# A change to a kernel

A Trainium2 kernel in raw Bass. Each change is traced through the code before it is run; then its result is given, and at the end why.

## The inputs

From the reference program:

~~~python
D_MODEL = 1024
BATCH = 1
SEQ = 512
DEPTH = 2
D_RNN = 1024
RNN_BLOCKS = 16
RNN_BLOCK = D_RNN // RNN_BLOCKS
CONV_WIDTH = 4
LRU_C = 8.0
N_HEADS = 16
QK_NOPE = 64
QK_ROPE = 32
V_HEAD = 64
Q_LORA = 384
KV_LORA = 256
ROPE_THETA = 10000.0
Q_BLOCK = 128
D_MIX = N_HEADS * V_HEAD
IN_WIDTH = 2 * D_RNN + Q_LORA + KV_LORA + QK_ROPE + 2 * D_MIX
D_FF = 3 * D_MODEL
FFN_CONV_WIDTH = 3
ALPHA = (2 * DEPTH) ** 0.25
BETA = (8 * DEPTH) ** -0.25
EPS = 1e-6
NEG_INF = -1e30
HY_WIDTH = D_MODEL // 4
HY_GROUPS = 4
ATT_WIDTH = D_MODEL // 2
ATT_HEADS = 4
ATT_HEAD_DIM = ATT_WIDTH // (2 * ATT_HEADS)
POOL_WINDOWS = (2, 4, 8, 16)
POOL_WIDTH = D_MODEL - HY_WIDTH - ATT_WIDTH
POOL_GROUP = POOL_WIDTH // len(POOL_WINDOWS)
IN_WIDTH_2 = 3 * HY_WIDTH + 3 * ATT_WIDTH + POOL_WIDTH
ROPE_THETA_2 = 500000.0
ROPE_DIM = ATT_HEAD_DIM // 4
HY_EMB = 33
HY_BANDS = (HY_EMB - 1) // 2
HY_FILTER_HIDDEN = 64
HY_DECAY_TARGET = 1e-2
HY_FAST_DECAY = 0.3
HY_SLOW_DECAY = 1.5
HY_SHIFT = 0.0
def setup_inputs(seed=0):
    out = dict(first_inputs(seed))
    for name, value in second_inputs(seed + 1).items():
        if name != "x":
            out[name + "_2"] = value
    return out
def setup_inputs(seed=0):
    import zlib
    import numpy as np
    out = dict(_drawn_inputs(seed))
    spreads = {}
    factors = {'gx_b': 8.0,
     'ga_b': 27.099,
     'q_norm_g': 8.0,
     'kv_norm_g': 8.0,
     'ffn_conv_b': 3.672,
     'hy_conv_b_2': 3.948,
     'hy_fb1_2': 6.194,
     'hy_freq1_2': 5.392,
     'hy_fb2_2': 4.656,
     'hy_freq2_2': 5.101,
     'att_lq1_2': 7.924,
     'att_lk1_2': 5.522,
     'att_lk2_2': 11.13,
     'att_subln_g_2': 3.466,
     'pool_b_2': 7.706,
     'pool_scale_2': 4.454,
     'moe_bgc_2': 7.952,
     'moe_bgf_2': 25.298,
     'ple_bg_2': 26.165,
     'att_lq2_2': 4.401}
    for name, (base, spread) in spreads.items():
        noise = np.random.default_rng([zlib.crc32(name.encode()), seed]).standard_normal(out[name].shape)
        drawn = base * np.exp(spread * noise) if base else spread * noise
        out[name] = jnp.asarray(drawn.astype(out[name].dtype))
    for name, factor in factors.items():
        out[name] = (out[name] * factor).astype(out[name].dtype)
    return out
~~~

## The kernel

This version passes the check below. Parts that the changes do not touch are left out, as marked.

~~~python
from contextlib import ExitStack
from itertools import product
import numpy as np
import concourse.bass as bass
from concourse import mybir
F32 = mybir.dt.float32
F32R = mybir.dt.float32r
I32 = mybir.dt.int32
ALU = mybir.AluOpType
ACT = mybir.ActivationFunctionType
AXX = mybir.AxisListType.X
ds = bass.ds
P = 128
S = 512
D = 1024
DEPTH = 2
HEAD = 1
C8 = D // P
# ... lines 19 to 23 left out
FC = FF // P
# ... lines 25 to 68 left out
CST, NCST = columns([("ident", P), ("mask", P), ("invf", 1), ("sign", 1)])
class Count:
    def __init__(self, sem):
        self.sem, self.n, self.off = sem, 0, 0
# ... lines 73 to 98 left out
class Shared:
    def __init__(self, nc, mem, ps):
        self.ps = ps
        self.xh = mem.at("xh", 0, [P, C8, S], F32R)
# ... lines 103 to 108 left out
        self.ones_d = mem.at("ones_d", 207.25, [P, P])
        self.eps = mem.at("eps", 207.0625, [P, 4])
        self.tk = mem.at("tk_1", 207.125, [P, 6, 4])
# ... lines 112 to 115 left out
def split_unit(g, nc, sem, sh, slot, split_slot, n, apart=None):
# ... lines 117 to 161 left out
def three(nc, out, wh, wl, xh, xl, first, last, **kw):
    nc.tensor.matmul(out, wh, xh, start=first, stop=False, **kw)
    nc.tensor.matmul(out, wh, xl, start=False, stop=False, **kw)
    return nc.tensor.matmul(out, wl, xh, start=False, stop=last, **kw)
def unit_products(pe, nc, sem, sh, xh, xl, bank, n, parity, first=True, last=True, ready=None, order=range(8), apart=None):
    pe.wait_ge(sem["w_split"], n + 1)
    wh, wl = apart or (sh.wh[:, parity, :, :], sh.wl[:, parity, :, :])
    for k in order:
        if ready is not None and k in ready:
            pe.wait_ge(sem[ready[k][0]], ready[k][1])
        mm = three(nc, bank, wh[:, k, :], wl[:, k, :], xh[:, k, :], xl[:, k, :],
                   first and k == order[0], last and k == order[-1])
    mm.then_inc(sem["unit_done"], 1)
def two_units(pe, nc, sem, sh, xh, xl, banks, n, parity, ready, order=tuple(range(C8)), at_first=1):
    def high_rows(i, k):
        pe.wait_ge(sem["xh_ready"], ready + max(i + 1, at_first))
        if i == 0 and at_first > 1:
            pe.wait_ge(sem["xa_ready"], ready + at_first)
        for j in range(2):
            u = (parity + j) % 2
            nc.tensor.matmul(banks[j], sh.wh[:, u, k, :], xh[:, k, :], start=i == 0, stop=False, skip_group_check=True)
            nc.tensor.matmul(banks[j], sh.wl[:, u, k, :], xh[:, k, :], start=False, stop=False, skip_group_check=True)
    def low_rows(i, k):
        pe.wait_ge(sem["x_ready"], ready + i + 1)
        for j in range(2):
            u = (parity + j) % 2
            mm = nc.tensor.matmul(banks[j], sh.wh[:, u, k, :], xl[:, k, :], start=False, stop=i == C8 - 1, skip_group_check=True)
            if i == C8 - 1:
                mm.then_inc(sem["unit_done"], 1)
    pe.wait_ge(sem["w_split"], n + 2)
    for i, k in enumerate(order):
        high_rows(i, k)
        if i:
            low_rows(i - 1, order[i - 1])
    low_rows(C8 - 1, order[-1])
def counts(layer, per_layer):
# ... lines 198 to 204 stand in the diff
    ps_sum7, ps_sq7 = ps[:, 2, :], ps[:, 0, :]
    delta, square, var, std, rstd, part = (tk[:, n, :] for n in range(6))
    class Tensor:
        def first_mean(self, pe):
            pe.wait_ge(sem["z_ready"], z0 + 1)
            nc.tensor.matmul(ps_shift, ones_c, z[:, 0, :], start=True, stop=True).then_inc(sem["shift_mm"], 1)
        def sums(self, pe, filling=lambda step: None):
            def token_sums(out, src):
                for j in range(4):
                    mm = nc.tensor.matmul(out[:, j:j + 1], src[:, j * P:j * P + P], ones_d[:, 0:1], start=True, stop=True)
                return mm
            def every_channel(out, src):
                for j in range(4):
                    mm = nc.tensor.matmul(out[:, j * P:j * P + P], src[:, j:j + 1].to_broadcast([P, P]), ident, start=True, stop=True)
                return mm
            pe.wait_ge(sem["za_ready"], r + 1)
            token_sums(ps_sum, za).then_inc(sem["sum_part"], 1)
            filling(0)
            pe.wait_ge(sem["z_ready"], z0 + C8)
            token_sums(ps_sum7, z[:, C8 - 1, :]).then_inc(sem["sum_mm"], 1)
            pe.wait_ge(sem["sq_acc"], (r + 1) * (C8 - 2))
            token_sums(ps_sq, sqa).then_inc(sem["sqs_part"], 1)
            pe.wait_ge(sem["sq_part"], (r + 1) * C8)
            token_sums(ps_sq7, sqb[:, (C8 - 1) % 2, :]).then_inc(sem["sqs_mm"], 1)
            filling(1)
            pe.wait_ge(sem["delta_ready"], r + 1)
            every_channel(ps_delta, delta).then_inc(sem["delta_mm"], 1)
            pe.wait_ge(sem["rstd_there"], r + 1)
            every_channel(ps_rstd, rstd).then_inc(sem["rstd_mm"], 1)
            filling(2)
    class Vector:
        def before(self, dve, do, m):
            V = nc.vector
            if of_x:
# ... lines 239 to 241 left out
            dve.wait_ge(sem["t_ready"], t0 + m + 1)
            V.scalar_tensor_tensor(z[:, m, :], xl[:, m, :], ALPHA, ps_res, ALU.mult, ALU.add).then_inc(sem["t_taken"], 1)
            dve.wait_ge(sem["t_taken"], t0 + m + 1)
            if m >= 2:
                do(V.tensor_tensor(z[:, m, :], z[:, m, :], ps_shift, ALU.subtract))
        def add(self, dve, do, m, bank):
            V = nc.vector
            if of_x and m < 2:
                V.scalar_tensor_tensor(z[:, m, :], z[:, m, :], ALPHA, bank, ALU.mult, ALU.add).then_inc(sem["z_ready"], 1)
            else:
                V.tensor_tensor(z[:, m, :], z[:, m, :], bank, ALU.add).then_inc(sem["z_ready"], 1)
            dve.wait_ge(sem["z_ready"], z0 + m + 1)
            if m == 1:
                dve.wait_ge(sem["shift_mm"], r + 1)
                for k in range(2):
                    V.tensor_tensor(z[:, k, :], z[:, k, :], ps_shift, ALU.subtract).then_inc(sem["zs_ready"], 1)
                dve.wait_ge(sem["zs_ready"], 2 * (r + 1))
                do(V.tensor_tensor(za, z[:, 0, :], z[:, 1, :], ALU.add))
            elif m == 2:
                do(V.tensor_tensor(ps_acc, za, z[:, m, :], ALU.add))
            elif m == C8 - 2:
                V.tensor_tensor(za, z[:, m, :], ps_acc, ALU.add).then_inc(sem["za_ready"], 1)
            elif 2 < m < C8 - 2:
                do(V.tensor_tensor(ps_acc, z[:, m, :], ps_acc, ALU.add))
        def normalise(self, dve, do):
            V = nc.vector
            dve.wait_ge(sem["sum_part"], r + 1)
            do(V.tensor_copy(part, ps_sum[:, 0:4]))
            dve.wait_ge(sem["sum_mm"], r + 1)
            V.tensor_tensor(delta, part, ps_sum7[:, 0:4], ALU.add).then_inc(sem["delta_ready"], 1)
            do(V.tensor_tensor(ps_sum7[:, 4:8], part, ps_sum7[:, 0:4], ALU.add))
            dve.wait_ge(sem["delta_ready"], r + 1)
            do(V.tensor_tensor(square, delta, ps_sum7[:, 4:8], ALU.mult))
            dve.wait_ge(sem["sqs_part"], r + 1)
            do(V.tensor_tensor(square, ps_sq[:, 0:4], square, ALU.subtract))
            dve.wait_ge(sem["sqs_mm"], r + 1)
            V.tensor_tensor(var, square, ps_sq7[:, 0:4], ALU.add).then_inc(sem["var_ready"], 1)
            dve.wait_ge(sem["std_there"], r + 1)
            V.reciprocal(rstd, std).then_inc(sem["rstd_there"], 1)
            dve.wait_ge(sem["delta_mm"], r + 1)
            def centre(k):
                do(V.tensor_tensor(z[:, k, :], z[:, k, :], ps_delta, ALU.subtract))
            centre(0)
            centre(1)
# ... lines 286 to 291 stand in the diff
        def residual(self, act, m):
            if m:
                act.wait_ge(sem["t_taken"], t0 + m)
            nc.scalar.activation(ps_res, xh[:, m, :], ACT.Copy, scale=ALPHA).then_inc(sem["t_ready"], 1)
        def root_there(self, act):
            nc.scalar.activation(eps_copy, eps, ACT.Sqrt).then_inc(sem["sqrt_there"], 1)
        def squares(self, act, m):
            if m < 2:
                act.wait_ge(sem["zs_ready"], 2 * r + m + 1)
            else:
                act.wait_ge(sem["z_ready"], z0 + m + 1)
                act.wait_ge(sem["sq_acc"], r * (C8 - 2) + (m - 2 if m > 2 else 1))
            nc.scalar.activation(sqb[:, m % 2, :], z[:, m, :], ACT.Square).then_inc(sem["sq_part"], 1)
        def root(self, act):
            act.wait_ge(sem["var_ready"], r + 1)
            nc.scalar.activation(std, var, ACT.Sqrt, bias=eps).then_inc(sem["std_there"], 1)
# ... lines 308 to 314 stand in the diff
            if m:
                g.wait_ge(sem["sq_part"], r * C8 + m + 1)
            if m == 1:
                nc.gpsimd.tensor_tensor(sqa, sqb[:, 0, :], sqb[:, 1, :], ALU.add).then_inc(sem["sq_acc"], 1)
            if m > 1:
                g.wait_ge(sem["sq_acc"], r * (C8 - 2) + m - 1)
                nc.gpsimd.tensor_tensor(sqa, sqa, sqb[:, m % 2, :], ALU.add).then_inc(sem["sq_acc"], 1)
        def low_parts(self, g):
            for k in range(C8):
                g.wait_ge(sem["xa_ready"], x0 + k + 1)
                nc.gpsimd.tensor_tensor(xl[:, k, :], z[:, k, :], xh[:, k, :], ALU.subtract).then_inc(sem["x_ready"], 1)
    return Tensor(), Vector(), Scalar(), Pool()
def entry_sums(nc, sem, sh, r, x0, ident, ones_d, bias, shift_b, eps, sqb, sqa, tk):
    ps, z = sh.ps, sh.z
    ps_bias, ps_sums, ps_sq, ps_sq7, ps_delta = ps[:, 7, 256:256 + C8], ps[:, 1, 0:4 * C8], ps[:, 3, 0:4], ps[:, 2, 0:4], ps[:, 4, :]
    delta, square, var, std, rstd, part = (tk[:, n, :] for n in range(6))
    class Tensor:
        def mean_bias(self, pe):
            nc.tensor.matmul(ps_bias, ones_d, bias, start=True, stop=True).then_inc(sem["bias_mm"], 1)
        def sums(self, pe):
            def token_sums(out, src):
                for j in range(4):
                    mm = nc.tensor.matmul(out[:, j:j + 1], src[:, j * P:j * P + P], ones_d[:, 0:1], start=True, stop=True)
                return mm
            for k in range(C8):
                pe.wait_ge(sem["xa_ready"], x0 + k + 1)
                mm = token_sums(ps_sums[:, 4 * k:4 * k + 4], z[:, k, :])
            mm.then_inc(sem["sum_mm"], 1)
            pe.wait_ge(sem["sq_acc"], (r + 1) * (C8 - 2))
            token_sums(ps_sq, sqa).then_inc(sem["sqs_part"], 1)
            pe.wait_ge(sem["sq_part"], (r + 1) * C8)
            token_sums(ps_sq7, sqb[:, (C8 - 1) % 2, :]).then_inc(sem["sqs_mm"], 1)
            pe.wait_ge(sem["delta_ready"], r + 1)
            for j in range(4):
                nc.tensor.matmul(ps_delta[:, j * P:j * P + P], delta[:, j:j + 1].to_broadcast([P, P]), ident, start=True, stop=True)
    class Vector:
        def shift(self, dve, do):
            V = nc.vector
            dve.wait_ge(sem["bias_mm"], 1)
            do(V.reduce_sum(part[:, 0:1], ps_bias, AXX))
            do(V.tensor_scalar(shift_b, bias, part[:, 0:1], None, ALU.subtract))
# ... lines 356 to 367 left out
    class Scalar:
        def rows(self, act, gain, zn):
            def square(k):
                act.wait_ge(sem["xa_ready"], x0 + k + 1)
                if k >= 2:
                    act.wait_ge(sem["sq_acc"], r * (C8 - 2) + (k - 2 if k > 2 else 1))
                nc.scalar.activation(sqb[:, k % 2, :], z[:, k, :], ACT.Square).then_inc(sem["sq_part"], 1)
            for k in range(C8 + 1):
                if k < C8:
                    act.wait_ge(sem["zn_ready"], zn + k + 1)
                    nc.scalar.activation(z[:, k, :], z[:, k, :], ACT.Identity, scale=gain(k), bias=shift_b[:, k:k + 1]
                                         ).then_inc(sem["xa_ready"], 1)
                if k:
                    square(k - 1)
            act.wait_ge(sem["var_ready"], r + 1)
            nc.scalar.activation(std, var, ACT.Sqrt, bias=eps).then_inc(sem["std_there"], 1)
    class Pool:
        def add_squares(self, g):
            for m in range(1, C8 - 1):
                g.wait_ge(sem["sq_part"], r * C8 + m + 1)
                if m == 1:
                    nc.gpsimd.tensor_tensor(sqa, sqb[:, 0, :], sqb[:, 1, :], ALU.add).then_inc(sem["sq_acc"], 1)
                else:
                    g.wait_ge(sem["sq_acc"], r * (C8 - 2) + m - 1)
                    nc.gpsimd.tensor_tensor(sqa, sqa, sqb[:, m % 2, :], ALU.add).then_inc(sem["sq_acc"], 1)
    return Tensor(), Vector(), Scalar(), Pool()
def entry_norm(nc, sem, sh, ident, par, g0, b0, tk):
    ps, z, xh, xl = sh.ps, sh.z, sh.xh, sh.xl
    ps_delta, ps_rstd, rstd = ps[:, 4, :], ps[:, 5, :], tk[:, 4, :]
    def tensor(pe):
        for j in range(4):
            mm = nc.tensor.matmul(ps_rstd[:, j * P:j * P + P], rstd[:, j:j + 1].to_broadcast([P, P]), ident, start=True, stop=True)
        mm.then_inc(sem["in_rstd"], 1)
    def vector(dve, do):
        V = nc.vector
        for k in range(2):
            do(V.tensor_tensor(z[:, k, :], z[:, k, :], ps_delta, ALU.subtract))
# ... lines 405 to 417 stand in the diff
            g.wait_ge(sem["xa_ready"], k + 1)
            nc.gpsimd.tensor_tensor(xl[:, k, :], z[:, k, :], xh[:, k, :], ALU.subtract).then_inc(sem["x_ready"], 1)
    return tensor, vector, scalar, pool
LN_SEMS = ["z_ready", "sqrt_there", "xa_ready", "xh_ready", "x_ready"]
SHIFT_SEMS = ["shift_mm", "zs_ready", "t_ready", "t_taken", "sq_part", "sq_acc", "za_ready", "sum_part", "sum_mm", "sqs_part", "sqs_mm", "delta_ready", "var_ready",
              "std_there", "rstd_there", "delta_mm", "rstd_mm", "zn_ready"]
STREAM_SEMS = [f"w_in{j}" for j in range(RAW)] + ["w_turn", "w_hi", "w_split", "unit_done"]
def reduce_angle(dve, nc, step, r, ang, n):
    step.step(dve, nc.vector.tensor_scalar(n, ang, 1.0 / TWO_PI, MAGIC, ALU.mult, ALU.add))
    step.step(dve, nc.vector.tensor_scalar(n, n, -MAGIC, None, ALU.add))
    step.step(dve, nc.vector.scalar_tensor_tensor(r, n, -PI2_A, ang, ALU.mult, ALU.add))
    step.step(dve, nc.vector.scalar_tensor_tensor(r, n, -PI2_B, r, ALU.mult, ALU.add))
    step.step(dve, nc.vector.scalar_tensor_tensor(r, n, -PI2_C, r, ALU.mult, ALU.add))
    step.step(dve, nc.vector.tensor_scalar(r, r, PI_DOWN, -PI_DOWN, ALU.min, ALU.max))
def first_block(nc, mem, sh, d_x, d_pos, d_cst, d_w, d_gw, d_par, d_par2):
    with ExitStack() as ctx:
        ps, xh, xl = sh.ps, sh.xh, sh.xl
        at = mem.at
        qt = at("qt", 64, [P, 2, S])
        rt = at("rt", 68, [P, 2, S])
        kt = at("kt", 72, [P, 2, 2, S])
        hid_h = at("hid_h", 80, [P, FC, S], F32R)
        hid_l = at("hid_l", 128, [P, FC, S], F32R)
        gate_r = at("gate_r", 80, [P, C8, S])
        merged_h = at("merged_h", 80, [P, C8, S], F32R)
        rnn_in = at("rnn_in", 96, [P, C8, S])
        vals = at("vals", 112, [P, 4, D])
        merged_l = at("merged_l", 128, [P, C8, S], F32R)
        lat_h = at("lat_h", 144, [P, KVC + QC, S], F32R)
        lat_l = at("lat_l", 154, [P, KVC + QC, S], F32R)
        gw = at("gw", 64, [P, PAIRS, 2, 64])
        lat_sq = at("lat_sq", 166, [P, KVC + QC, S])
        av = at("av", 128, [P, PAIRS, S])
        m2a = at("m2a", 164, [P, EARLY, S])
# ... lines 452 to 465 left out
        cst, ones_d, eps, par2, tk, apart_next = sh.cst, sh.ones_d, sh.eps, sh.par2, sh.tk, sh.apart
# ... lines 467 to 470 left out
        sqb = at("sqb", 176, [P, 2, S])
        sqa = at("sqa", 180, [P, S])
        za = at("za", 182, [P, S])
        ones_c = at("ones_c", 203.1875, [P, P])
# ... lines 475 to 477 left out
        names = (STREAM_SEMS + SHIFT_SEMS + ["z_ready", "x_ready", "xa_ready", "xh_ready", "sqrt_there",
                 "gw_in", "par_in", "cst_in", "pos_in", "first_in0", "first_in1", "first_in2", "first_in3", "first_hi0", "first_hi1",
                 "first_xh", "first_xl", "consts", "x_in0", "x_in1", "x_in2", "x_in3",
                 "lat_evac", "x_tap", "conv_ready", "lat_sq", "lat_add", "lat_mm", "lat_std", "lat_rstd", "lat_scaled", "lat_high", "lat_ready",
                 "kpe_sum", "kpe_ready", "dve_step", "ang_ready", "sin_ready", "abs_ready", "expl_ready", "lru_ready", "half_ready",
                 "gate_mm", "gate_sig", "a_ready", "th_ready", "w1_ready", "m2_ready", "mu_ready", "g_ready", "rnn_done",
                 "v_mm", "v_ready", "q_mm", "k_mm", "qn_ready", "qr_ready", "k_ready", "s_mm", "nmax_ready", "p_ready",
                 "t_mm", "pt_ready", "pn_ready", "y_mm", "y_taken", "merged", "gb_sig", "ga_sig",
                 "ff_tap", "ff_conv", "ff_gelu", "ff_done", "bias_mm"])
        sem, sem_range = sems(nc, ctx, names)
        def chunk(t, k):
            return t[:, k, :] if isinstance(k, int) else t[:, ds(k, 1), :]
        def one(t, k):
            return t[:, k:k + 1] if isinstance(k, int) else t[:, ds(k, 1)]
        def col(layer, name, k=0):
            return one(pars[layer], k + PAR1[name][0])
        SCORE_BANK, SCORE_AT = (0, 0, 1, 2), (0, P, 0, 0)
        PB_AT = (7 * P, 8 * P, 4 * P, 0)
        PT_KEYS = (0, 4 * P, 7 * P, 9 * P)
        PT_DONE = ((4, 0, 4, (0,)), (3, 4, 3, (1,)), (5, 7, 3, (2, 3)))
        ORDER = (3, 2, 0, 1)
        def gate_unit(p, which):
            base = U_ATT + PER_PAIR * p
            return base + which + (1 if p < PAIRS - 1 else 0)
        def qk_unit(p):
            return U_ATT + PER_PAIR * (p - 1) if p else U_QK0
        def g_unit(m):
            return U_G + m + (1 if m >= EARLY else 0)
        def x_bank(m):
            return (U_X + m) % 4
        def v_bank(t):
            return (t + 2) % 4
        def g_bank(m):
            return (m + 2) % 4 if m < EARLY else (4, 3)[m - EARLY]
        def m2(p):
            return m2a[:, p, :] if p < EARLY else m2b[:, p - EARLY, :]
        ident = cst[:, CST["ident"][0]:CST["ident"][0] + P]
        mask = cst[:, CST["mask"][0]:CST["mask"][0] + P]
# ... lines 516 to 522 stand in the diff
        pos = at("pos", 196, [P, S], I32)
        with nc.Block() as block:
            @block.sync
            def _(sp):
                def load_rows(q):
                    sp.dma_start(sh.z[:, 2 * q:2 * q + 2, :], d_x[:, 2 * q:2 * q + 2, :]).then_inc(sem[f"x_in{q}"], 16)
                def load_first(j):
                    sp.dma_start(sh.ring[:, j, :], d_w[j:j + 1].rearrange("a p n -> p (a n)")).then_inc(sem[f"first_in{j}"], 16)
                load_rows(0)
                sp.wait_ge(sem["x_in0"], 16)
                load_rows(1)
                load_first(1)
                sp.wait_ge(sem["x_in1"], 16)
                load_rows(2)
                load_rows(3)
                sp.wait_ge(sem["x_in2"], 16)
                load_first(2)
                sp.dma_start(cst[:, :], d_cst).then_inc(sem["cst_in"], 16)
                sp.dma_start(pos[:, :], d_pos).then_inc(sem["pos_in"], 16)
                load_first(3)
                for layer in range(DEPTH):
                    sp.dma_start(pars[layer][:, :], d_par[layer:layer + 1].rearrange("a p n -> p (a n)")).then_inc(sem["par_in"], 16)
                for layer in range(DEPTH):
                    at = counts(layer, PER1)
                    gates_from = U_X // 2
                    if layer:
                        stream_units(sp, sem, sh.ring, d_w, 0, layer * U1, layer * U1 + gates_from)
                        sp.wait_ge(sem["x_ready"], at("x_ready", 0))
                    else:
                        sp.wait_ge(sem["first_xl"], C8)
                    sp.dma_start(gw[:, :, :, :], d_gw[layer * PAIRS:layer * PAIRS + PAIRS].rearrange("a p (k m) -> p a k m", m=64)
                                 ).then_inc(sem["gw_in"], 16)
                    stream_units(sp, sem, sh.ring, d_w, 0, layer * U1 + (gates_from if layer else 0), layer * U1 + U_DOWN + 3 * DOWN_PER)
                    if layer == DEPTH - 1:
# ... lines 557 to 563 left out
            def _(g):
                nc.gpsimd.memset(ones_d[:, :], 1.0 / D).then_inc(sem["consts"], 1)
                nc.gpsimd.memset(ones_c[:, :], 1.0 / P).then_inc(sem["consts"], 1)
                nc.gpsimd.memset(eps[:, 3:4], EPS1).then_inc(sem["consts"], 1)
                nc.gpsimd.memset(eps[:, 0:1], LN_EPS).then_inc(sem["consts"], 1)
                nc.gpsimd.memset(eps[:, 1:2], 1e-6).then_inc(sem["consts"], 1)
# ... lines 570 to 606 left out
            def _(pe):
                pe.sem_inc(sem["unit_done"], SPLIT)
                for layer in range(DEPTH):
                    at = counts(layer, PER1)
                    def unit(bank, n, parity, xh=sh.xh, xl=sh.xl, **kw):
                        unit_products(pe, nc, sem, sh, xh, xl, bank, at("w_split", n), parity, **kw)
                    if layer:
                        two_units(pe, nc, sem, sh, xh, xl, (ps[:, 0, :], ps[:, 1, :]), layer * U1, 0, at("x_ready", -C8))
# ... lines 615 to 621 left out
                    def latent_sums():
                        for n, k in enumerate((0, KVC)):
                            pe.wait_ge(sem["lat_add"], at("lat_add", n + 1))
                            nc.tensor.matmul(ps[:, 4 + n, :], ones_d[:, :], lat_sq[:, k, :], start=True, stop=True
# ... lines 626 to 680 left out
                    def half_gate(bank, n, half):
                        if half == 0:
                            pe.wait_ge(sem["w_split"], at("w_split", n + 1))
                        for k in range(4 * half, 4 * half + 4):
                            mm = three(nc, bank, sh.wh[:, n % 2, k, :], sh.wl[:, n % 2, k, :], xh[:, k, :], xl[:, k, :],
# ... lines 686 to 698 left out
                    def turn(h):
# ... lines 700 to 704 left out
                        for bank, first, _, keys in PT_DONE:
                            if bank == 5 and h >= 2 and h % 2 == 0:
                                pe.wait_ge(sem["y_taken"], at("y_taken", h // 2))
                            for j in keys:
                                for b in range(j, 4):
                                    to = PT_KEYS[j] - first * P + (b - j) * P
                                    mm = nc.tensor.transpose(ps[:, bank, to:to + P], pb[:, h % 2, PB_AT[b] + j * P:PB_AT[b] + j * P + P], ident)
# ... lines 712 to 796 left out
                    two_units(pe, nc, sem, sh, xh, xl, (ps[:, 0, :], ps[:, 1, :]), at("w_split", U_UP), U_UP % 2, at("x_ready", 0))
# ... lines 798 to 820 left out
            def _(act):
# ... lines 822 to 824 left out
                for k in range(C8):
                    act.wait_ge(sem[f"x_in{k // 2}"], 16)
                    nc.scalar.activation(xh[:, k, :], sh.z[:, k, :], ACT.Copy).then_inc(sem["first_xh"], 1)
# ... lines 828 to 830 left out
                for layer in range(DEPTH):
                    at = counts(layer, PER1)
                    act.wait_ge(sem["abs_ready"], at("abs_ready", 1))
                    nc.scalar.activation(lru[:, 1, :], lru[:, 0, :], ACT.Exp, scale=-1.0).then_inc(sem["expl_ready"], 1)
# ... lines 835 to 844 left out
                    def rnn_gates(p):
# ... lines 846 to 851 left out
                        nc.scalar.activation(tx[upper, i, :], ps[upper, 6, :], ACT.Tanh, scale=0.5, bias=x_bias[upper, :])
                        act.wait_ge(sem["gate_mm"], at("gate_mm", 2 * p + 2))
                        nc.scalar.activation(tx[lower, i, :], ps[lower, 7, :], ACT.Tanh, scale=0.5, bias=x_bias[lower, :]
# ... lines 855 to 857 left out
                        nc.scalar.activation(ta[upper, i, :], ps[lower, 6, :], ACT.Tanh, scale=0.5, bias=a_bias[lower, :])
                        nc.scalar.activation(ta[lower, i, :], ps[upper, 7, :], ACT.Tanh, scale=0.5, bias=a_bias[upper, :]
                                             ).then_inc(sem["gate_sig"], 1)
                        act.wait_ge(sem["gate_sig"], at("gate_sig", 2 * p + 2))
                        nc.scalar.activation(av[:, p, :], ta[:, i, :], ACT.Exp, scale=lru[:, 5, p:p + 1], bias=lru[:, 5, p:p + 1]
                                             ).then_inc(sem["a_ready"], 1)
                        act.wait_ge(sem["a_ready"], at("a_ready", 2 * p + 1))
                        nc.scalar.activation(ta[:, i, :], ta[:, i, :], ACT.Tanh, scale=lru[:, 4, p:p + 1], bias=lru[:, 4, p:p + 1]
                                             ).then_inc(sem["th_ready"], 1)
                        nc.scalar.activation(m2(p), av[:, p, :], ACT.Square).then_inc(sem["a_ready"], 1)
                    for m in range(C8):
                        act.wait_ge(sem["unit_done"], at("unit_done", SPLIT + U_X + m + 1))
                        nc.scalar.activation(rnn_in[:, m, :], ps[:, x_bank(m), :], ACT.Identity, scale=col(layer, "conv_w", 3 * C8 + m),
                                             bias=col(layer, "conv_b", m)).then_inc(sem["x_tap"], 1)
                        if m == 0:
                            for n, (bank, width) in enumerate(((4, KVC * P), (5, QC * P))):
                                act.wait_ge(sem["lat_mm"], at("lat_mm", n + 1))
                                nc.scalar.activation(stat[:, n, :], ps[:, bank, :], ACT.Sqrt, scale=float(D) / width,
                                                     bias=eps[:, 3:4]).then_inc(sem["lat_std"], 1)
# ... lines 877 to 897 left out
                    def evac_q(h, bank):
# ... lines 899 to 902 left out
                        nc.scalar.activation(qt[0:64, h % 2, :], ps[0:64, bank, :], ACT.Copy, scale=SCALE1).then_inc(sem["qn_ready"], 1)
# ... lines 904 to 907 left out
                    def expo(h):
                        for i, b in enumerate(ORDER):
                            act.wait_ge(sem["nmax_ready"], at("nmax_ready", 4 * h + (i + 1 if i < 2 else 4)))
                            n, c = (b + 1) * P, h % 4 * 4 + b
                            nc.scalar.activation(pb[:, h % 2, PB_AT[b]:PB_AT[b] + n], ps[:, SCORE_BANK[b], SCORE_AT[b]:SCORE_AT[b] + n],
                                                 ACT.Exp, bias=small[:, 1, c:c + 1], accum_out=small[:, 2, c:c + 1]
# ... lines 914 to 931 left out
                    for p in range(PAIRS):
# ... lines 933 to 943 left out
                        nc.scalar.activation(tb[:, :], ps[:, 6, :], ACT.Tanh, scale=0.5).then_inc(sem["gb_sig"], 1)
                        evac_pt(h + 1)
                        act.wait_ge(sem["unit_done"], at("unit_done", SPLIT + gate_unit(p, 1) + 1))
                        nc.scalar.activation(tga[:, :], ps[:, 7, :], ACT.Tanh, scale=0.5).then_inc(sem["ga_sig"], 1)
# ... lines 948 to 957 left out
                    with act.Fori(0, FC // 4) as i:
                        for j in range(4):
                            f = i * 4 + j
                            act.wait_ge(sem["ff_done"], at("ff_done", HEAD + (f - 1 if j else f)))
                            for half in range(2):
                                act.wait_ge(sem["unit_done"], at("unit_done", SPLIT + f * 2 + (U_UP + half + 1)))
                                nc.scalar.activation(taps[:, j % 2, half, :], ps[:, 2 * j + half, :], ACT.Identity,
                                                     scale=col(layer, "ffw", f + (2 * 2 * FC + half * FC)),
                                                     bias=col(layer, "ffb", f + half * FC)).then_inc(sem["ff_tap"], 1)
# ... lines 967 to 979 left out
            def _(dve):
# ... lines 981 to 986 left out
                for k in range(C8):
                    dve.wait_ge(sem["first_xh"], k + 1)
                    nc.vector.tensor_tensor(xl[:, k, :], sh.z[:, k, :], xh[:, k, :], ALU.subtract).then_inc(sem["first_xl"], 1)
# ... lines 990 to 1003 left out
                for layer in range(DEPTH):
                    at = counts(layer, PER1)
                    V = nc.vector
                    par = pars[layer]
# ... lines 1008 to 1011 left out
                    lam = par[:, PAR1["lam"][0]:PAR1["lam"][0] + C8]
# ... lines 1013 to 1015 left out
                    g0 = PAR1["gx_b"][0]
                    V.tensor_scalar(half_b[:, :], par[:, g0:g0 + 2 * C8], 0.5, None, ALU.mult).then_inc(sem["half_ready"], 1)
# ... lines 1018 to 1180 left out
                    def residual(norm, u0, per_tile, shift=None):
                        for m in range(C8):
                            if shift is not None and m == 4:
                                shift(dve, do)
# ... lines 1185 to 1210 left out
                    residual(norms[2 * layer + 1][1], U_DOWN, DOWN_PER, entry[1].shift if layer == DEPTH - 1 else None)
# ... lines 1212 to 1244 left out
PAR2, NPAR2 = columns([("hw", 9 * HYC), ("hb", 3 * HYC), ("fb1", 1), ("fr1", 1), ("fb2", 1), ("fr2", 1),
                       ("bias", HYC), ("lq1", 1), ("lq2", 1), ("lk1", 1), ("lk2", 1), ("lam0", 1), ("lam1", 1),
# ... lines 1247 to 1249 left out
CST2, NCST2 = columns([("ident", P), ("out_g", C8), ("out_b", C8)])
# ... lines 1251 to 1259 left out
PER2 = {"w_split": U2, "unit_done": U2, "z_ready": C8, "x_ready": 2 * C8, "xa_ready": 2 * C8, "xh_ready": 2 * C8, "par_in2": 16, "tab_in": 32,
# ... lines 1261 to 1277 left out
def second_block(nc, mem, sh, sems_before, d_cst, d_tab, d_w, first_unit, d_par, d_p, d_pw, d_rt, d_eu, d_ed, xrows, yrows, out):
    with ExitStack() as ctx:
        ps, z, xh, xl = sh.ps, sh.z, sh.xh, sh.xl
# ... lines 1281 to 1322 left out
        apart, par, ones_d, eps, tk1 = sh.apart, sh.par2, sh.ones_d, sh.eps, sh.tk
# ... lines 1324 to 1340 left out
        tk = at_("tk", 192, [P, 5, 4])
# ... lines 1342 to 1359 left out
        ones_c = at_("ones_c2", 206.25, [P, P])
        sqb = at_("sqb2", 148, [P, 2, S])
        sqa = at_("sqa2", 152, [P, S])
        za = at_("za2", 154, [P, S])
        names = (STREAM_SEMS + LN_SEMS + SHIFT_SEMS + ["par_in2", "cst_in2", "tab_in", "trig_in", "p_in", "proj_evac2", "cos_done", "ot_taken", "hy_tap",
# ... lines 1365 to 1373 left out
                 "tk_mean", "tk_sq", "tk_std", "tk_rstd", "tk_norm", "tk_last", "xt_mm", "pg_sig", "pp_done", "pt_hi", "pt_lo", "pq_mm", "pq_evac", "stored", "in_rstd", "in_rows", "consts"])
        sem, sem_range = sems(nc, ctx, names)
        def chunk(t, k):
            return t[:, k, :] if isinstance(k, int) else t[:, ds(k, 1), :]
        def col(name, k=0, n=1, rows=P):
            at_ = PAR2[name][0] + k
            return par[0:rows, at_:at_ + n]
# ... lines 1381 to 1383 left out
        ident = con("ident")
# ... lines 1385 to 1406 left out
        entry = entry_norm(nc, sem, sh, sh.cst[:, 0:P], par, PAR2["in_g"][0], PAR2["in_b"][0], tk1)
        norms = [shifted_norm(nc, sem, sh, layer, (1 + layer) * C8, (1 + 2 * layer) * C8, layer * C8, ident, ones_c[:, :], ones_d[:, :],
                              eps[:, 0:1], eps[:, 2:3], lambda k: col("ln1_g", k), lambda k: col("ln1_b", k),
                              sqb, sqa[:, :], za[:, :], tk1, False) for layer in range(DEPTH)]
        nc.all_engine_barrier(sems_to_clear=range(min(sem_range.start, sems_before.start), max(sem_range.stop, sems_before.stop)))
        with nc.Block() as block:
            @block.sync
            def _(sp):
                for layer in range(DEPTH):
# ... lines 1416 to 1453 left out
                    if layer + 1 < DEPTH:
                        sp.dma_start(par[:, :], d_par[layer + 1:layer + 2].rearrange("a p n -> p (a n)")).then_inc(sem["par_in2"], 16)
# ... lines 1456 to 1472 left out
            def _(g):
# ... lines 1474 to 1477 left out
                nc.gpsimd.memset(ones_c[:, :], 1.0 / P).then_inc(sem["consts"], 1)
                for layer in range(DEPTH):
# ... lines 1480 to 1585 left out
                    for c in range(3):
                        g.wait_ge(sem["tk_rstd"], at("tk_rstd", c + 1))
                        nc.gpsimd.tensor_scalar(yg[:, 2 * c, :], yg[:, 2 * c, :], tk[:, 1, c:c + 1], tk[:, 4, c:c + 1], ALU.add, ALU.mult
                                                ).then_inc(sem["tk_norm"], 1)
                    if layer + 1 < DEPTH:
                        for i, k in enumerate(LAST_FIRST):
                            g.wait_ge(sem["xa_ready"], at("xa_ready", 2 * C8 + i // 2 * 2 + 2))
                            g.wait_ge(sem["xh_ready"], at("xh_ready", 2 * C8 + i + 1))
                            nc.gpsimd.tensor_tensor(xl[:, k, :], z[:, k, :], xh[:, k, :], ALU.subtract).then_inc(sem["x_ready"], 1)
# ... lines 1595 to 1601 left out
            def _(pe):
                pe.sem_inc(sem["unit_done"], SPLIT)
                for layer in range(DEPTH):
                    at = counts(layer, PER2)
                    T = nc.tensor
                    def unit(bank, n, parity, rh=xh, rl=xl, **kw):
# ... lines 1608 to 1612 left out
                    two_units(pe, nc, sem, sh, xh, xl, (ps[:, 6, :], ps[:, 7, :]), at("w_split", V_POOL), 0, at("x_ready", 0),
# ... lines 1614 to 1642 left out
                    for q in range(AC):
# ... lines 1644 to 1647 left out
                        for kk, t in [(kk, t) for t in range(4) for kk in range(2)] if q == 0 else product(range(2), range(4)):
# ... lines 1649 to 1651 left out
                            mm = three(nc, ps[:, t, :], xh[:, k, tok], xl[:, k, tok], flat(sh.wh, n, kk), flat(sh.wl, n, kk),
# ... lines 1653 to 1662 left out
                    def hyena_half(j, half):
# ... lines 1664 to 1667 left out
                        for k in range(4 * half, 4 * half + 4):
                            mm = three(nc, ps[:, 6 + j % 2, :], sh.wh[:, n % 2, k, :], sh.wl[:, n % 2, k, :], xh[:, k, :], xl[:, k, :],
# ... lines 1670 to 1672 left out
                    def values_out():
                        pe.wait_ge(sem["hy_v"], at("hy_v", HYC))
                        for c in range(HYC):
                            for t in range(4):
                                mm = T.transpose(ps[:, 6 + c, t * P:t * P + P], hy[:, 4 + c, tokens(t)], ident)
# ... lines 1678 to 1721 left out
                    def turn(n):
# ... lines 1723 to 1729 left out
                        for j in range(4):
                            mm = T.transpose(ps[:, 4, j * P:j * P + P], pexp[:, n % 2, 0, j * P:j * P + P], ident)
# ... lines 1732 to 1741 left out
                    def turn_out(h):
                        pe.wait_ge(sem["o_nrm"], at("o_nrm", h + 1))
                        pe.wait_ge(sem["at_ready"], at("at_ready", 4 * AHEADS if h == AHEADS - 1 else 4 * h + 7))
                        for b in range(4):
                            mm = T.transpose(ps[:, 4, b * P:b * P + P], osb[:, h % 2, b, :], ident)
# ... lines 1747 to 1837 left out
                    two_units(pe, nc, sem, sh, xh, xl, (ps[:, 0, :], ps[:, 1, :]), at("w_split", V_PLEG), V_PLEG % 2, at("x_ready", C8))
                    pe.wait_ge(sem["router_ready"], at("router_ready", 1))
                    pe.wait_ge(sem["xa_ready"], at("xa_ready", 2 * C8))
# ... lines 1841 to 1844 left out
                    def rows_out(n):
# ... lines 1846 to 1848 left out
                        for k in range(4):
                            mm = T.transpose(ps[:, 4 + half, k * P:k * P + P], z[:, half * 4 + k, t * P:t * P + P], ident)
# ... lines 1851 to 1880 left out
                    def turn_rows(j):
# ... lines 1882 to 1886 left out
                        for k in range(C8):
                            mm = T.transpose(ps[:, turn_bank(j) + k // 4, k % 4 * P:k % 4 * P + P], xg[:, j % 2, k * P:k * P + P], ident)
# ... lines 1889 to 1913 left out
                    def turn_hidden(j):
                        pe.wait_ge(sem["hact"], at("hact", j + 1))
                        for f in range(EC):
                            mm = T.transpose(ps[:, 4, f * P:f * P + P], hact[:, f * P:f * P + P], ident)
# ... lines 1918 to 1944 left out
                    for c in range(4):
# ... lines 1946 to 1949 left out
                        for k in range(C8):
                            mm = T.transpose(ps[:, 2 * c + k // 4, k % 4 * P:k % 4 * P + P], z[:, k, c * P:c * P + P], ident)
                        mm.then_inc(sem["zt_mm"], 1)
                    pe.wait_ge(sem["zt_taken"], at("zt_taken", 4))
                    for c in range(4):
# ... lines 1955 to 1958 left out
                        for i, k in enumerate(LAST_FIRST):
                            mm = T.transpose(ps[:, k, c * P:c * P + P], yg[:, 2 * c, k * P:k * P + P], ident)
# ... lines 1961 to 1963 left out
            def _(act):
                for layer in range(DEPTH):
# ... lines 1966 to 1974 left out
                    def hy_tile(j):
                        u = HY_ORDER[j]
                        act.wait_ge(sem["unit_done"], at("unit_done", SPLIT + hy_unit(j) + 1))
                        A(hy[:, u, :], ps[:, 6 + j % 2, :], ACT.Identity, scale=col("hw", 3 * HYC + u), bias=col("hb", u)
# ... lines 1979 to 1986 left out
                    for n in range(2 * AC):
                        act.wait_ge(sem["unit_done"], at("unit_done", SPLIT + V_QK + n + 1))
                        A(qk[:, n, :], ps[:, n % 4, :], ACT.Copy, scale=0.125 if n < AC else 1.0).then_inc(sem["proj_evac2"], 1)
# ... lines 1990 to 2019 left out
                    def expo(n):
# ... lines 2021 to 2023 left out
                        for c in range(2):
                            A(pexp[:, n % 2, c, :], ps[:, 2 * (n % 2) + c, :], ACT.Exp,
                              bias=small[:, n % 2, 2 + c:3 + c], accum_out=small[:, n % 2, 4 + c:5 + c]
# ... lines 2027 to 2032 left out
                    def head_out(n):
# ... lines 2034 to 2038 left out
                        A(osb[:, h % 2, b, :], ps[:, 5, 0:P], ACT.Copy, scale=r).then_inc(sem["o_sc"], 1)
                        unread = hid[:, 0, 0:P] if n > NORM_AT[-1] else spec[:, 0, 0:P]
                        A(unread, ps[:, 5, 0:P], ACT.Square, scale=r, accum_out=headv[:, h % 2, b:b + 1]
                          ).then_inc(sem["o_sq"], 1)
                        if b == 3:
                            act.wait_ge(sem["o_sq"], at("o_sq", n + 1))
                            A(headv[:, h % 2, 4:8], headv[:, h % 2, 0:4], ACT.Sqrt, scale=1.0 / P, bias=eps[:, 0:1]
                              ).then_inc(sem["o_std"], 1)
                        if n == 3:
                            act.wait_ge(sem["norm_mm"], at("norm_mm", 1))
                            A(lamt[:, 6:8], ps[:, 5, P:P + 2], ACT.Sqrt, bias=eps[:, 1:2]).then_inc(sem["norm_std"], 1)
# ... lines 2050 to 2076 left out
                    for m in range(C8):
# ... lines 2078 to 2080 left out
                        if m == 2:
                            act.wait_ge(sem["p_in"], at("p_in", 32))
                            A(early_ph[:, :, :], early_p[:, :, :], ACT.Copy, scale=0.5).then_inc(sem["pt_hi"], 1)
# ... lines 2084 to 2093 left out
                    A(pT_h[:, :, :], pT[:, :, :], ACT.Copy, scale=0.5).then_inc(sem["pt_hi"], 1)
# ... lines 2095 to 2104 left out
                    for m in range(C8):
# ... lines 2106 to 2109 left out
                        A(to, ps[:, m % 4, :], ACT.Tanh, scale=0.5, bias=half_b[:, m:m + 1]).then_inc(sem["pg_sig"], 1)
# ... lines 2111 to 2159 left out
                    A(eps[:, 2:3], eps[:, 0:1], ACT.Sqrt)
                    for c in range(4):
                        act.wait_ge(sem["tk_mean"], at("tk_mean", c + 1))
                        A(yg[:, 2 * c + 1, :], yg[:, 2 * c, :], ACT.Square, bias=tk[:, 1, c:c + 1], accum_out=tk[:, 2, c:c + 1]
                          ).then_inc(sem["tk_sq"], 1)
                        act.wait_ge(sem["tk_sq"], at("tk_sq", c + 1))
                        A(tk[:, 3, c:c + 1], tk[:, 2, c:c + 1], ACT.Sqrt, scale=1.0 / D, bias=eps[:, 0:1]).then_inc(sem["tk_std"], 1)
                    if layer + 1 < DEPTH:
                        act.wait_ge(sem["par_in2"], at("par_in2", 32))
                    for i, k in enumerate(LAST_FIRST):
                        if i % 4 == 0:
                            act.wait_ge(sem["xt_mm"], at("xt_mm", 7 + i // 4))
                        if layer + 1 < DEPTH:
                            g_, b_ = col("in_g", k), col("in_b", k)
                            if i % 2:
                                act.wait_ge(sem["xa_ready"], at("xa_ready", 2 * C8 + i))
                            A(xh[:, k, :], ps[:, k, :], ACT.Identity, scale=g_, bias=b_).then_inc(sem["xh_ready"], 1)
                        elif i % 2 == 0:
                            g_, b_ = con("out_g", k, 1), con("out_b", k, 1)
                            A(z[:, k, :], ps[:, k, :], ACT.Identity, scale=g_, bias=b_).then_inc(sem["xa_ready"], 1)
            @block.vector
            def _(dve):
                step = Count(sem["dve_step2"])
                dve.sem_inc(sem["z_ready"], C8)
                for layer in range(DEPTH):
# ... lines 2185 to 2333 left out
                    def hyena_out():
                        dve.wait_ge(sem["att_done"], at("att_done", AHEADS - 1))
                        dve.wait_ge(sem["unit_done"], at("unit_done", SPLIT + V_OUT))
                        for c in range(HYC):
                            do(V.tensor_scalar(tmp[:, c, :], hy[:, 4 + c, :], col("bias", c), None, ALU.mult))
# ... lines 2339 to 2387 left out
                    do(V.tensor_tensor(fold[:, :], ident[:, 0:20], ident[:, 32:52], ALU.add))
                    for g in (64, 96):
                        do(V.tensor_tensor(fold[:, :], fold[:, :], ident[:, g:g + 20], ALU.add))
# ... lines 2391 to 2456 left out
                    E = EXPERTS
# ... lines 2458 to 2477 left out
                    more, upto, shift = rsc[:, 3, 0:E], rsc[:, 3, E:2 * E], rsc[:, 3, 2 * E:3 * E]
# ... lines 2479 to 2482 left out
                    do(V.tensor_tensor(shift, upto, more, ALU.subtract))
                    do(V.scalar_tensor_tensor(shift, shift, float(P), con_rt("over"), ALU.mult, ALU.add))
                    rank = ps[:, 7, P:P + 4 * E].rearrange("p (t e) -> p t e", e=E)
                    where, far = by_expert(4), by_expert(5)
                    do(V.scalar_tensor_tensor(far, rank, float(P), shift.unsqueeze(1).to_broadcast([P, 4, E]), ALU.is_ge, ALU.mult))
# ... lines 2488 to 2577 left out
                    def pick_rows(c):
                        dve.wait_ge(sem["zt_mm"], at("zt_mm", c + 1))
                        dve.wait_ge(sem[f"yg_in{c}"], at(f"yg_in{c}", 16))
                        V.scalar_tensor_tensor(yg[:, 2 * c, :], yg[:, 2 * c, :], 1.0, ps[:, 2 * c:2 * c + 2, :].rearrange("p a b -> p (a b)"),
                                               ALU.mult, ALU.add, accum_out=tk[:, 0, c:c + 1]).then_inc(sem["zt_taken"], 1)
                        dve.wait_ge(sem["zt_taken"], at("zt_taken", c + 1))
                        V.tensor_scalar(tk[:, 1, c:c + 1], tk[:, 0, c:c + 1], -1.0 / D, None, ALU.mult).then_inc(sem["tk_mean"], 1)
                    def row_norm(c):
                        dve.wait_ge(sem["tk_std"], at("tk_std", c + 1))
                        V.reciprocal(tk[:, 4, c:c + 1], tk[:, 3, c:c + 1]).then_inc(sem["tk_rstd"], 1)
                        if c == 3:
                            dve.wait_ge(sem["tk_rstd"], at("tk_rstd", 4))
                            V.tensor_scalar(yg[:, 2 * c, :], yg[:, 2 * c, :], tk[:, 1, c:c + 1], tk[:, 4, c:c + 1], ALU.add, ALU.mult
# ... lines 2591 to 2598 left out
                    for i, k in enumerate(LAST_FIRST):
                        if i % 4 == (0 if layer + 1 < DEPTH else 1):
                            dve.wait_ge(sem["xt_mm"], at("xt_mm", 7 + i // 4))
                        if layer + 1 < DEPTH:
                            k = LAST_FIRST[i ^ 1]
                            if i % 2:
                                dve.wait_ge(sem["xh_ready"], at("xh_ready", 2 * C8 + i))
                            V.tensor_scalar(z[:, k, :], ps[:, k, :], col("in_g", k), col("in_b", k), ALU.mult, ALU.add
                                            ).then_inc(sem["xa_ready"], 1)
# ... lines 2608 to 2614 left out
        sh = Shared(nc, mem, ps)
# ... lines 2616 to 2631 left out
def _first_layout(a):
    out = {}
    w1, gw, par = [], [], []
    for l in range(DEPTH):
# ... lines 2636 to 2664 left out
        par.append(np.concatenate([own[n] if n in own else _cols(a[n][l]) for n in (
# ... lines 2666 to 2669 left out
    out["par1"] = np.stack(par)
# ... lines 2671 to 2686 left out
def _tables():
# ... lines 2688 to 2694 left out
    cst["ident"] = np.eye(P)
# ... lines 2696 to 2707 left out
    za = (wp[:, None] * bands[None, :]).astype(np.float64)
    cst["z"] = _rows(np.concatenate([tt[:, None], np.cos(za), -np.sin(za)], 1).T)
# ... lines 2710 to 2718 left out
def _second_layout(a):
# ... lines 2720 to 2724 left out
    w2, par, ple, expert_up, expert_down = [], [], [], [], []
    for l in range(DEPTH):
# ... lines 2727 to 2748 left out
        parts = {
# ... lines 2750 to 2752 left out
            "bias": _cols(a["hy_bias_2"][l]),
# ... lines 2754 to 2765 left out
        par.append(np.concatenate([parts[n] for n in PAR2], 1))
# ... lines 2767 to 2775 left out
    out["par2"] = np.stack(par)
# ... lines 2777 to 2796 left out
~~~

## The check

Each version is built for the chip and then run in the instruction-level simulator with its race detector on. The run must end, and the outputs must be finite and agree with the reference within bounds. A version can fail by a data race, a semaphore race, a deadlock, NaN or inf, wrong values, a read of memory that it has not written, or a refusal by the build. The simulator fills memory that was never written with NaN and refuses most reads of bytes that still belong to an earlier tile. The race detector takes semaphore waits and drains, with what follows from them, as order. Queue order serves between TensorE's matmuls and transposes, except in the row-tile case below; on another engine it does not order a compute instruction's write after an earlier compute instruction's read, whatever the distance. It also counts as data races, when nothing orders them, two engines on one PSUM bank and 32-partition quadrant, reads included; two matmuls from different row tiles of one tiling mode into one bank and quadrant; and two Pool instructions in which different Q7 cores both read or both write the same 16 partitions, the cores being counted from each operand's start partition. A wait on an engine's compute instruction covers its earlier compute instructions. Most reads of SBUF or PSUM bytes last written under another tensor's name are refused, padding included.

## Change 1, to the kernel above

~~~diff
--- before.py
+++ after.py
@@ -198,7 +198,7 @@
     def at(name, value):
         return value + layer * per_layer[name]
     return at
-def shifted_norm(nc, sem, sh, r, z0, x0, t0, ident, ones_c, ones_d, eps, eps_copy, gain, shift, sqb, sqa, za, tk, of_x):
+def shifted_norm(nc, sem, sh, r, z0, x0, t0, ident, ones_c, ones_d, eps, eps_copy, gain, shift, sqb, sqa, za, tk, of_x, own_first=True):
     ps, z, xh, xl = sh.ps, sh.z, sh.xh, sh.xl
     ps_shift, ps_res, ps_acc, ps_sum, ps_sq = ps[:, 4, :], ps[:, 5, :], ps[:, 6, :], ps[:, 7, :], ps[:, 4, :]
     ps_delta, ps_rstd = ps[:, 5, :], ps[:, 6, :]
@@ -286,6 +286,9 @@
             dve.wait_ge(sem["rstd_mm"], r + 1)
             for k in range(C8):
                 V.tensor_tensor(z[:, k, :], z[:, k, :], ps_rstd, ALU.mult).then_inc(sem["zn_ready"], 1)
+                if k == 0 and own_first:
+                    dve.wait_ge(sem["zn_ready"], r * C8 + 1)
+                    V.tensor_scalar(xh[:, 0, :], z[:, 0, :], gain(0), shift(0), ALU.mult, ALU.add).then_inc(sem["xh_ready"], 1)
                 if k + 2 < C8:
                     centre(k + 2)
     class Scalar:
@@ -308,7 +311,10 @@
         def normalise(self, act):
             for k in range(C8):
                 act.wait_ge(sem["zn_ready"], r * C8 + k + 1)
-                nc.scalar.activation(xh[:, k, :], z[:, k, :], ACT.Identity, scale=gain(k), bias=shift(k)).then_inc(sem["xh_ready"], 1)
+                if k == 0 and own_first:
+                    act.wait_ge(sem["xh_ready"], x0 + 1)
+                else:
+                    nc.scalar.activation(xh[:, k, :], z[:, k, :], ACT.Identity, scale=gain(k), bias=shift(k)).then_inc(sem["xh_ready"], 1)
                 nc.scalar.activation(z[:, k, :], z[:, k, :], ACT.Identity, scale=gain(k), bias=shift(k)).then_inc(sem["xa_ready"], 1)
     class Pool:
         def add_squares(self, g, m):
@@ -405,13 +411,19 @@
         dve.wait_ge(sem["in_rstd"], 1)
         for k in range(C8):
             V.tensor_tensor(z[:, k, :], z[:, k, :], ps_rstd, ALU.mult).then_inc(sem["in_rows"], 1)
+            if k == 0:
+                dve.wait_ge(sem["in_rows"], 1)
+                V.tensor_scalar(xh[:, 0, :], z[:, 0, :], par[:, g0:g0 + 1], par[:, b0:b0 + 1], ALU.mult, ALU.add).then_inc(sem["xh_ready"], 1)
             if k + 2 < C8:
                 do(V.tensor_tensor(z[:, k + 2, :], z[:, k + 2, :], ps_delta, ALU.subtract))
     def scalar(act):
         for k in range(C8):
             act.wait_ge(sem["in_rows"], k + 1)
             g, b = par[:, g0 + k:g0 + k + 1], par[:, b0 + k:b0 + k + 1]
-            nc.scalar.activation(xh[:, k, :], z[:, k, :], ACT.Identity, scale=g, bias=b).then_inc(sem["xh_ready"], 1)
+            if k == 0:
+                act.wait_ge(sem["xh_ready"], 1)
+            else:
+                nc.scalar.activation(xh[:, k, :], z[:, k, :], ACT.Identity, scale=g, bias=b).then_inc(sem["xh_ready"], 1)
             nc.scalar.activation(z[:, k, :], z[:, k, :], ACT.Identity, scale=g, bias=b).then_inc(sem["xa_ready"], 1)
     def pool(g):
         for k in range(C8):
@@ -516,7 +528,7 @@
         norms = [shifted_norm(nc, sem, sh, 2 * layer + n, (2 * layer + n) * C8, (2 * layer + n) * C8, layer * C8, ident, ones_c[:, :],
                               ones_d[:, :], eps[:, 3:4], eps[:, 2:3],
                               lambda k, layer=layer, n=n: col(layer, f"ln{n + 1}_g", k), lambda k, layer=layer, n=n: col(layer, f"ln{n + 1}_b", k),
-                              sqb, sqa[:, :], za[:, :], tk, n == 1) for layer in range(DEPTH) for n in range(2)]
+                              sqb, sqa[:, :], za[:, :], tk, n == 1, own_first=2 * layer + n < 2 * DEPTH - 1) for layer in range(DEPTH) for n in range(2)]
         ln2_b = PAR1["ln2_b"][0]
         entry = entry_sums(nc, sem, sh, 2 * DEPTH, (2 * DEPTH - 1) * C8, ident, ones_d[:, :], pars[DEPTH - 1][:, ln2_b:ln2_b + C8],
                            shift_b[:, :], eps[:, 0:1], sqb, sqa[:, :], tk)
~~~

### Trace

1. The hunks, in order.
 - The `shifted_norm` signature gains `own_first=True`.
 - Its `Vector.normalise` gains a wait on `zn_ready` and a `tensor_scalar` from z[:,0] to xh[:,0], which increments `xh_ready`.
 - Its `Scalar.normalise` replaces the k=0 activation into xh with a wait on `xh_ready` at x0+1. The in-place write of z stays.
 - `entry_norm` gets the same move, with `in_rows` at 1 and `xh_ready` at 1, and gain and bias from `par`.
 - The first block's norms pass `own_first=2 * layer + n < 2 * DEPTH - 1`. The second block's norms use the default. No buffer or bank is added.

2. Operands. `gain(0)` in the first block reaches `one(pars[layer], k + PAR1[name][0])`, a [P,1] slice, and `col("ln1_g", 0)` in the second is also [P,1]. The Trainium skill's page on scalar operands allows two pointer scalars of one dtype. The output is F32R, and the Vector engine already writes `xl[:, k, :]` beside it with `tensor_tensor`. The input z is SBUF and full height. All are legal.

3. Which norms move. With DEPTH=2, 2*layer+n is 0,1,2,3 and the comparison is against 3: True, True, True, False. Norm 3 is finished by `entry_sums.rows`, which never writes xh and produces no `xh_ready`. With False, Vector makes no stray increment there, so the exclusion fits.

4. Read after write on z[:,0]. For k=0 Vector multiplies z[:,0] and increments `zn_ready`. Before norm r the count is 8r, since each norm gives 8. The wait at `r * C8 + 1` therefore needs exactly this instruction. For r=2 it is 17. In `entry_norm`, `in_rows` starts at 0 after the clear and the wait is 1. Both reads are closed by a semaphore, one of the cures that the skill's Vector page names for a same-engine read after write.

5. Does ScalarE overwrite z[:,0] while Vector reads it? ScalarE waits for `zn_ready` 8r+1, then for `xh_ready` x0+1, and only then activates z in place. The x0+1 increment sits on Vector's `tensor_scalar` itself, so the read is complete.

6. `xh_ready` counts in the first block. Norm 0: x0=0, Vector gives 1, ScalarE's k=1 gives 2, k=4 gives 5, k=7 gives 8. Norm 1 has x0=8: 9, then 10 to 16. Norm 2 has x0=16: 17 to 24. Could ScalarE's k=1 increment overtake Vector's? It follows ScalarE's wait for x0+1, so no.

7. Could Vector's 9 arrive before ScalarE's 8? TensorE's `two_units` waits for `xh_ready` up to ready+8 before the later products, Vector waits for those products' results before its residual, and then waits for `rstd_mm`. The old increments are all ordered before the new one. A TensorE wait at ready+i+1 with i=0 now means Vector's tile 0, and at i=1 ScalarE's tile 1, still in row order.

8. Second block counts. Entry gives 1 to 8, layer 0's norm has x0=8 and gives 9 to 16, the layer's end gives 17 to 24 on ScalarE, which Pool awaits through `at("xh_ready", 2 * C8 + i + 1)`, and layer 1's norm has x0=24. ScalarE waits at 1, 9 and 25. Each threshold is reached only by Vector's new increment. PER2 holds 16 per layer, unchanged.

9. Pool. `low_parts` waits only on `xa_ready` x0+k+1 and then reads xh[:,k]. For k=0 the writer of xh is no longer the engine whose semaphore is waited on. Is the read unordered? The `xa_ready` increment is on ScalarE's z activation, issued after its wait on `xh_ready`. Vector write, ScalarE wait, `xa_ready`, Pool read: the chain holds. `entry_norm`'s pool has the same chain at k+1=1.

10. Write after read on xh[:,0]. ScalarE's `residual` reads xh[:,m] and used to share the queue with the writer. Its increment is `t_ready`, and Vector waits for `t0 + m + 1` for every m, so the read of tile 0 is finished. TensorE's readers of xh precede the residual products and `rstd_mm`, which Vector awaits. Pool's earlier read of xh[:,0] went to `x_ready`, on which TensorE waits before those products. Vector's own early read, giving `first_xl`, precedes the same chain: the sync queue waits for 8 before gate weights go in, and the first units consume xl. Their printed waits are in left-out lines.

11. Could a filling matmul read xh after `rstd_mm`? The old ScalarE write came straight after `zn_ready`, which itself follows `rstd_mm` on Vector, and had no further printed wait. The new write has the same TensorE predecessor, so nothing moves ahead of such a read.

12. Parameters. In the first block Vector reads `lam` and `gx_b` from the same `pars[layer]` before the norms, under one DMA per layer, so ln gains are there. In the second, Vector uses `col("bias", c)` before the layer norm. The entry reads `par[:, g0:g0+1]` on Vector at once after the barrier. The second block's sync code loads only `layer + 1`, and `first_block` receives `d_par2`, so layer 0's parameters are loaded before the semaphore-clearing barrier. The wait on that load is in left-out lines. The later reload of par comes after the norm's reads.

13. Values. ScalarE forms z with one rounding while Vector rounds mult and add separately, so xh may differ in its last bits. Pool then forms xl as z minus that xh, so xh+xl still recovers z. At layer end z and xh already come from different engines. The difference vanishes in the low part.

14. Deadlock. Vector's new instruction needs only its own `zn_ready` or `in_rows`. ScalarE waits on Vector, and nothing on Vector before it needs ScalarE's normalise. There is no cycle.

15. Forecast: the change should pass. The riskiest access is Pool's read of xh[:,0] behind `xa_ready` alone, closed by `act.wait_ge(sem["xh_ready"], x0 + 1)` ahead of that increment. The residual doubt is the unseen wait covering par2 at the entry.

Verdict before the run: it passes the check (chance of passing: 88 in 100).

### Result

The version passed the check.

## Why change 1 passed

A near version failed with a data race:

~~~text
RaceCondition: Single-core race (core 0)
WRITE(z_54) without proper synchronization with prior op READ(z_54) which is DVE instruction #1330, but this WRITE is only synchronized with DVE instructions through #1329.
[cut]
~~~

From that version to this one:

~~~diff
--- before.py
+++ after.py
@@ -529,5 +529,5 @@
                               ones_d[:, :], eps[:, 3:4], eps[:, 2:3],
                               lambda k, layer=layer, n=n: col(layer, f"ln{n + 1}_g", k), lambda k, layer=layer, n=n: col(layer, f"ln{n + 1}_b", k),
-                              sqb, sqa[:, :], za[:, :], tk, n == 1) for layer in range(DEPTH) for n in range(2)]
+                              sqb, sqa[:, :], za[:, :], tk, n == 1, own_first=2 * layer + n < 2 * DEPTH - 1) for layer in range(DEPTH) for n in range(2)]
         ln2_b = PAR1["ln2_b"][0]
         entry = entry_sums(nc, sem, sh, 2 * DEPTH, (2 * DEPTH - 1) * C8, ident, ones_d[:, :], pars[DEPTH - 1][:, ln2_b:ln2_b + C8],
~~~

The most breakable place is the last norm of the first block, with `2 * layer + n` equal to 3. ScalarE does not finish it through `Scalar.normalise`, which holds its in-place write of z[:,0] behind `act.wait_ge(sem["xh_ready"], x0 + 1)`. It is finished by `rows`, which waits only on `zn_ready` at `zn + k + 1` before `nc.scalar.activation(z[:, k, :], z[:, k, :], ...)`. That count is met by Vector's multiply, one instruction before the added `tensor_scalar` that reads z[:,0].

The near version left `own_first` at True there. Its message says a write of `z_54` is ordered with DVE only through #1329, while #1330 reads it. Likely #1329 is the multiply, #1330 the added `tensor_scalar` and the write is ScalarE's in `rows`; the message names only the DVE instructions.

`own_first=2 * layer + n < 2 * DEPTH - 1` gives 3 < 3, False, so that read does not exist. In the other norms, and in `entry_norm` through `act.wait_ge(sem["xh_ready"], 1)`, ScalarE waits for the read itself. The rule, from the message and the check's terms: a write needs a wait that covers the other engine's last read, not just the instruction before it.

On a chip. No chip run of this version is shown, and a pass in the simulator leaves that open.

The trace in hindsight. The forecast was right. Steps 3 and 5 decided it. Step 3 found that norm 3 ends in `rows` and must be excluded, but gave only "no stray increment" as the reason; the demonstrated danger is the unordered read of z[:,0]. Step 5 named that hazard for the other norms.

Step 10 rests on left-out lines: "for every m" holds for the printed tail of `before`, but the branch under `if of_x:` is not shown, and `t0` is the same for both norms of a layer. Step 12's parameter load is also unseen, and step 13's "rounds mult and add separately" is a guess. The pass shows that no ordering these accesses need was missing in the simulator; it does not show how Vector rounds.

To carry over. When a new read of a buffer is added in a shared helper, list for every instance which code next overwrites that buffer, and check that its wait covers the new read. An instance finished by a different routine needs its own check.
